# A change to a kernel

A Trainium2 kernel in Tile for eight cores. Each change is traced through the code before it is run; then its result is given, and at the end why.

## The inputs

From the reference program:

~~~python
D_MODEL = 2048
BATCH = 1
SEQ = 256
DEPTH = 1
DIFF_HEADS = 8
DIFF_HEAD_DIM = 64
DIFF_V_DIM = 2 * DIFF_HEAD_DIM
DIFF_WIDTH = DIFF_HEADS * DIFF_V_DIM
SWA_Q_HEADS = 16
SWA_KV_HEADS = 4
SWA_GROUP = SWA_Q_HEADS // SWA_KV_HEADS
SWA_HEAD_DIM = 64
SWA_WIDTH = SWA_Q_HEADS * SWA_HEAD_DIM
SWA_KV_WIDTH = SWA_KV_HEADS * SWA_HEAD_DIM
WINDOW = 128
Q_BLOCK = 128
D_FF = 5504
NORM_EPS = 1e-6
N_BRANCHES = 2
NEG_INF = -1e30
COL_SIZES = (DIFF_WIDTH, DIFF_WIDTH, DIFF_WIDTH, SWA_WIDTH, SWA_KV_WIDTH, SWA_KV_WIDTH, N_BRANCHES * D_MODEL)
IN_COLS = DIFF_WIDTH * 3 + SWA_WIDTH + 2 * SWA_KV_WIDTH + N_BRANCHES * D_MODEL
kernel_name = "hybrid_diffattn_swa_sink_gated_macaron"
_drawn_inputs = setup_float32
def setup_float32(seed: int = 0) -> dict:
    key = jax.random.key(0)
    ks = jax.random.split(key, 20)
    f32 = jnp.float32
    def w(k, shape, fan_in):
        return jax.random.normal(k, shape, f32) * (fan_in ** -0.5)
    def gain(k, dim):
        return 1.0 + 0.02 * jax.random.normal(k, (DEPTH, dim), f32)
    return {
        "x": jax.random.normal(ks[0], (BATCH, SEQ, D_MODEL), f32),
        "ffn1_norm_pre": gain(ks[1], D_MODEL),
        "ffn1_w_in": w(ks[2], (DEPTH, D_MODEL, 2 * D_FF), D_MODEL),
        "ffn1_w_out": w(ks[3], (DEPTH, D_FF, D_MODEL), D_FF),
        "ffn1_norm_post": gain(ks[4], D_MODEL),
        "mix_norm_pre": gain(ks[5], D_MODEL),
        "w_in": w(ks[6], (DEPTH, D_MODEL, IN_COLS), D_MODEL),
        "diff_lambda": 0.1 * jax.random.normal(ks[7], (DEPTH, 4, DIFF_HEAD_DIM), f32),
        "diff_subln": gain(ks[8], DIFF_V_DIM),
        "swa_sinks": 0.5 * jax.random.normal(ks[9], (DEPTH, SWA_Q_HEADS), f32),
        "w_branch_diff": w(ks[10], (DEPTH, DIFF_WIDTH, D_MODEL), DIFF_WIDTH),
        "w_branch_swa": w(ks[11], (DEPTH, SWA_WIDTH, D_MODEL), SWA_WIDTH),
        "w_out": w(ks[12], (DEPTH, D_MODEL, D_MODEL), D_MODEL),
        "mix_norm_post": gain(ks[13], D_MODEL),
        "ffn2_norm_pre": gain(ks[14], D_MODEL),
        "ffn2_w_in": w(ks[15], (DEPTH, D_MODEL, 2 * D_FF), D_MODEL),
        "ffn2_w_out": w(ks[16], (DEPTH, D_FF, D_MODEL), D_FF),
        "ffn2_norm_post": gain(ks[17], D_MODEL),
    }
def setup_float32(seed=0):
    import zlib
    import numpy as np
    out = dict(_drawn_inputs(seed))
    spreads = {}
    factors = {'ffn1_norm_pre': 3.036,
     'ffn1_norm_post': 4.606,
     'diff_subln': 11.218,
     'swa_sinks': 17.708,
     'mix_norm_post': 10.917,
     'ffn2_norm_pre': 18.579,
     'ffn2_norm_post': 117.278}
    for name, (base, spread) in spreads.items():
        noise = np.random.default_rng([zlib.crc32(name.encode()), seed]).standard_normal(out[name].shape)
        drawn = base * np.exp(spread * noise) if base else spread * noise
        out[name] = __import__('jax').numpy.asarray(drawn.astype(out[name].dtype))
    for name, factor in factors.items():
        out[name] = (out[name] * factor).astype(out[name].dtype)
    return out
def setup_inputs():
    return {k: jnp.asarray(v).astype(jnp.bfloat16) for k, v in setup_float32(0).items()}
~~~

## The kernel

This version passes the check below.

~~~python
import math
import numpy as np
import concourse.bass as bass
from concourse import mybir
BF = mybir.dt.bfloat16
F32 = mybir.dt.float32
ACT = mybir.ActivationFunctionType
OP = mybir.AluOpType
AX = mybir.AxisListType
ET = mybir.EngineType
P = 128
NKT = 16
def pos(k):
    return (k % 2) * 8 + k // 2
DFF = 688
NJ = 6
EPS = 1e-6
ALL8 = ("core_a", "core_b", "hbm")
def input_shard_spec():
    return {
        "ffn1_w_out": (None, ALL8, None),
        "ffn2_w_out": (None, ALL8, None),
        "w_branch_diff": (None, None, ALL8),
        "w_branch_swa": (None, None, ALL8),
        "w_out": (None, ALL8, None),
        "swa_sinks": (None, ALL8),
    }
def _dist_table():
    import ml_dtypes
    i = np.arange(P)[:, None]
    j = np.arange(P)[None, :]
    prev, diag = P + i - j, i - j
    far = 1e30
    own = np.where(diag >= 0, diag, far)
    return np.concatenate([prev, own, np.where(prev < 128, prev, far), own], 1).astype(ml_dtypes.bfloat16)
def _slopes():
    out = np.zeros((8, 4), np.float32)
    for r in range(8):
        out[r, 0] = -(2.0 ** (-8.0 * (r + 1) / 8))
        for h in range(2):
            out[r, 1 + h] = -np.float32(2.0 ** (-8.0 * (2 * r + h + 1) / 16))
    return out
def _consts_bf():
    import ml_dtypes
    c = np.zeros((P, 400), np.float32)
    c[:, 0:128] = np.eye(P)
    c[:, 128:256] = 1.0
    for p in range(P):
        c[p, 256 + p % 16] = 1.0
    e = np.zeros((P, 8, P), np.float32)
    for c_ in range(8):
        for p in range(P):
            e[p, c_, c_ * 16 + p % 16] = 1.0
    return np.concatenate([c[:, :272], e.reshape(P, 1024)], 1).astype(ml_dtypes.bfloat16)
def _own_sel():
    import ml_dtypes
    c = np.zeros((8, P, 16), np.float32)
    for r in range(8):
        for t in range(16):
            c[r, 16 * r + t, t] = 1.0
    return c.reshape(8 * P, 16).astype(ml_dtypes.bfloat16)
def kernel(tc, ins, outs):
    nc = tc.nc
    pid = nc.partition_id()
    out = outs[0]
    dist_d = nc.inline_tensor(_dist_table(), name="dist_tab")
    slope_d = nc.inline_tensor(_slopes(), name="slope_tab")
    cbf_d = nc.inline_tensor(_consts_bf(), name="const_bf")
    own_d = nc.inline_tensor(_own_sel(), name="own_sel")
    G8 = [list(range(8))]
    x = ins["x"]
    with (
        tc.sbuf_pool(name="per", bufs=1) as per,
        tc.sbuf_pool(name="wk", bufs=2) as wk,
        tc.psum_pool(name="ps", bufs=1) as ps,
        tc.manual_schedule(engines={ET.PE, ET.Activation, ET.DVE, ET.SP, ET.Pool}),
    ):
        def pa(dtype=F32):
            return ps.tile([P, 512 if dtype == F32 else 1024], dtype, tag="a", bufs=6, name="pa")
        def po(dtype=F32):
            return ps.tile([P, 512 if dtype == F32 else 1024], dtype, tag="o", bufs=2, name="po")
        loads = []
        def ld(out, in_, depth=None):
            d = nc.sync.dma_start(out=out, in_=in_)
            if depth is not None and len(loads) >= depth:
                tc.add_manual_dep(d.ins, loads[-depth].ins.name,
                                  mybir.DependencyInfo(mybir.DependencyClass.Sync, mybir.DependencyReason.DATA),
                                  reason="bounded load queue")
            loads.append(d)
        cbf = per.tile([P, 1296], BF, name="cbf")
        graw = per.tile([80, 128], BF, name="graw")
        xr = [per.tile([P, 2048], BF, name=f"xr{h}") for h in range(2)]
        W1 = [per.tile([P, 2, DFF], BF, name=f"w1_{k}") for k in range(NKT)]
        WR = per.tile([P, NKT, 2, 64], BF, name="wr")
        W2 = [per.tile([P, 2048], BF, name=f"w2_{j}") for j in range(NJ)]
        bias = per.tile([P, 3, 256], F32, name="bias")
        own = per.tile([P, 16], BF, name="own")
        dist = per.tile([P, 2, 256], BF, name="dist")
        slopes = per.tile([P, 4], F32, name="slopes")
        subln = per.tile([P, 128], BF, name="subln")
        lamr = per.tile([P, 256], BF, name="lamr")
        snk = per.tile([P, 2], BF, name="snk")
        WM = [per.tile([P, 4, 1152], BF, name=f"wm{g}") for g in range(4)]
        WO = per.tile([P, 2, 2048], BF, name="wo")
        gains = per.tile([P, 96], F32, name="gains")
        gperm = per.tile([P, 96], F32, name="gperm")
        gpp = per.tile([P, 2, 16], F32, name="gpp")
        gfin = per.tile([P, 256], BF, name="gfin")
        XT = [per.tile([P, NKT, P], BF, name=f"xt{h}") for h in range(2)]
        RB = [per.tile([P, P], F32, name=f"rb{h}") for h in range(2)]
        RR0 = [per.tile([P, 1], F32, name=f"rr{h}") for h in range(2)]
        XRES = [per.tile([P, NKT, 16], F32, name=f"xres{h}") for h in range(2)]
        identf = per.tile([P, P], F32, name="identf")
        onesf = per.tile([P, P], F32, name="onesf")
        modf = per.tile([P, P], F32, name="modf")
        cst = per.tile([P, 4], F32, name="cst")
        KT = per.tile([P, 2, 2, P], BF, name="kt_all")
        QZ = [per.tile([P, 4, P], BF, name=f"qz{h}") for h in range(2)]
        VV = per.tile([P, 2, 192], BF, name="vv")
        GT = [per.tile([P, 4, P], F32, name=f"gt{h}") for h in range(2)]
        RCV = [per.tile([P, 2048], BF, name=f"rcv{h}") for h in range(2)]
        HB = [per.tile([P, 2048], BF, name=f"hb{h}") for h in range(2)]
        OBT = [per.tile([P, 2048], BF, name=f"ob{h}") for h in range(2)]
        RBX = [[per.tile([P, P], F32, name=f"rbx{s}{h}") for h in range(2)] for s in range(2)]
        OB = [t[:].rearrange("p (r f) -> p r f", r=8) for t in OBT]
        FB = HB
        YP = xr
        WB = [XT[i][:].rearrange("p k t -> p (k t)").rearrange("p (r c) -> p r c", r=8) for i in range(2)]
        ident, ones, sel = cbf[:, 0:128], cbf[:, 128:256], cbf[:, 256:272]
        selc = cbf[:, 272:1296].rearrange("p (c m) -> p c m", c=8)
        wz = WO[:, 0, 0:512]
        nc.vector.memset(wz, 0.0)
        def warm(n):
            o = po()
            for _ in range(n):
                nc.tensor.matmul(o[:], wz[:, 0:P], wz, start=True, stop=True)
        def warm2():
            o = po()
            for _ in range(2):
                nc.tensor.matmul(o[:, 0:256], ident, cbf[:, 0:256], start=True, stop=True)
        nc.scalar.dma_start(out=graw[0:16, :], in_=ins["ffn1_norm_pre"][0, :].rearrange("(k d) -> k d", k=16))
        ld(cbf[:, 0:272], cbf_d[:, 0:272])
        for q in range(2):
            ld(xr[0][:, q * 1024:(q + 1) * 1024], x[0, 0:128, q * 1024:(q + 1) * 1024])
        for i, n in enumerate(["ffn1_norm_post", "mix_norm_pre", "mix_norm_post", "ffn2_norm_pre"]):
            nc.scalar.dma_start(out=graw[16 * i + 16:16 * i + 32, :], in_=ins[n][0, :].rearrange("(k d) -> k d", k=16))
        nc.scalar.preload_act_table_set("natural_log_exp_and_others")
        HT = [per.tile([P, NJ, P], BF, name=f"ht{h}") for h in range(2)]
        nc.gpsimd.memset(WR[:, :, :, 48:64], 0.0)
        nc.gpsimd.memset(W2[5][:, :], 0.0)
        for h in range(2):
            nc.gpsimd.memset(HT[h][:, 5, :], 0.0)
        for h in range(2):
            nc.gpsimd.memset(QZ[h][:].rearrange("p a t -> p (a t)"), 0.0)
        def load_w1(name, depth, mid=None):
            src = ins[name][0].rearrange("k (g c) -> k g c", g=2)
            for k in range(NKT):
                if depth is None:
                    ld(W1[k][:], src[k * P:(k + 1) * P, :, bass.ds(pid * DFF, DFF)])
                else:
                    for g in range(2):
                        ld(W1[k][:, g, :], src[k * P:(k + 1) * P, g, bass.ds(pid * DFF, DFF)], depth(k))
                if mid and k in mid:
                    mid[k]()
        def pack_rem(k):
            nc.gpsimd.tensor_copy(WR[:, k, :, 0:48], W1[k][:, :, 640:DFF])
        def load_w2(name, depth):
            w = 1024 if depth is None else 512
            for q in range(2048 // w):
                for j in range(NJ):
                    n = min(P, DFF - j * P)
                    cs = slice(q * w, q * w + w)
                    ld(W2[j][:n, cs], ins[name][0, j * P:j * P + n, cs], depth)
        def load_x1():
            ld(xr[1][:], x[0, 128:256, :])
            ld(own[:], own_d[bass.ds(pid * P, P), :])
        load_w1("ffn1_w_in", None, {1: load_x1})
        load_w2("ffn1_w_out", None)
        wi = ins["w_in"][0]
        half = pid // 2
        D, DG, DB = 6, 6, 5
        def load_small():
            ld(slopes[:], slope_d[bass.ds(pid, 1), :].broadcast_to([P, 4]))
            ld(dist[:].rearrange("p a b -> p (a b)"), dist_d[:, :])
        def load_qkv():
            for g in range(4):
                if g == 2:
                    load_small()
                rows = wi[g * 512:(g + 1) * 512, :].rearrange("(k p) c -> p k c", p=P)
                for k in range(4):
                    n = 4 if g < 2 else 2
                    for s in range(0, 4, n):
                        ld(WM[g][:, k, 128 * s:128 * (s + n)].rearrange("p (s c) -> p s c", s=n),
                           rows[:, k, 1024 * s:1024 * (s + n)].rearrange("p (s c) -> p s c", s=n)[:, :, bass.ds(pid * 128, 128)], 4 if g < 2 else 6)
                for s in range(2):
                    ld(WM[g][:, :, 512 + 64 * s:576 + 64 * s], rows[:, :, bass.ds(half * 64 + (4096 + 256 * s), 64)], D)
        def load_gates():
            for s in range(2):
                for g in range(4):
                    rows = wi[g * 512:(g + 1) * 512, :].rearrange("(k p) c -> p k c", p=P)
                    for k in range(0, 4, 2):
                        ld(WM[g][:, k:k + 2, 640 + 256 * s:896 + 256 * s],
                           rows[:, k:k + 2, bass.ds(pid * 256 + (4608 + 2048 * s), 256)], DG)
        def load_branch():
            for i, n in enumerate(["w_branch_diff", "w_branch_swa"]):
                for q in range(4):
                    ld(WB[i][:, 2 * q:2 * q + 2, :], ins[n][0, 256 * q:256 * q + 256, :].rearrange("(k p) c -> p k c", p=P), DB)
            for q in range(4):
                for j in range(2):
                    ld(WO[:, j, q * 512:(q + 1) * 512], ins["w_out"][0, j * P:(j + 1) * P, q * 512:(q + 1) * 512], DB)
        def load_late_small():
            ld(cbf[:, 272:1296], cbf_d[:, 272:1296], D)
            for c in range(8):
                ld(gfin[16 * c:16 * c + 16, :], ins["ffn2_norm_post"][0:1, 256 * c:256 * c + 256].broadcast_to([16, 256]), D)
        load_qkv()
        ld(lamr[:], ins["diff_lambda"].rearrange("o a d -> o (a d)").broadcast_to([P, 256]))
        ld(snk[:], ins["swa_sinks"][0:1, :].broadcast_to([P, 2]))
        ld(subln[:], ins["diff_subln"][0:1, :].broadcast_to([P, 128]))
        load_gates()
        GN = {n: i for i, n in enumerate(["pre1", "post1", "prem", "postm", "pre2"])}
        G1 = gains[:, 0:16]
        def gq(n):
            return gperm[:, 16 * GN[n]:16 * GN[n] + 16]
        for i, v in enumerate([EPS, math.log(0.5), math.log(0.8)]):
            nc.vector.memset(cst[:, i:i + 1], v)
        LB = {1.0: 0.0, 0.5: cst[:, 1:2], 0.8: cst[:, 2:3]}
        def rpow(dst, src, n, post):
            nc.scalar.activation(dst, src, ACT.Ln, bias=cst[:, 0:1], scale=1.0 / n)
            nc.scalar.activation(dst, dst, ACT.Exp, bias=LB[post], scale=-0.5)
        def sigm(dst, src):
            nc.vector.tensor_scalar(src, src, -43.0, None, OP.max)
            nc.scalar.activation(dst, src, ACT.Exp, scale=-1.0)
            nc.scalar.activation(dst, dst, ACT.Ln, bias=1.0)
            nc.scalar.activation(dst, dst, ACT.Exp, scale=-1.0)
        warm(7)
        gp = po(BF)
        nc.tensor.transpose(gp[:, 0:16], graw[0:16, :], ident[0:16, 0:16])
        nc.vector.tensor_copy(gains[:, 0:16], gp[:, 0:16])
        def gains_rest():
            gp = po(BF)
            nc.tensor.transpose(gp[:, 0:80], graw[:], ident[0:80, 0:80])
            nc.vector.tensor_copy(gains[:, 16:80], gp[:, 16:80])
            nc.vector.tensor_copy(gperm[:, 0:80].rearrange("p (n j c) -> p n j c", n=5, j=2), gains[:, 0:80].rearrange("p (n c j) -> p n j c", n=5, j=2))
            nc.vector.tensor_tensor(gpp[:, 0, :], gq("post1"), gq("prem"), OP.mult)
            nc.vector.tensor_tensor(gpp[:, 1, :], gq("postm"), gq("pre2"), OP.mult)
        def stage0_t(h):
            for q in range(2):
                tp = po(BF)
                for k in range(8):
                    kk = q * 8 + k
                    nc.tensor.transpose(tp[:, k * P:(k + 1) * P], xr[h][:, kk * P:(kk + 1) * P], ident)
                for q2 in range(2):
                    ks = slice(q * 8 + q2 * 4, q * 8 + q2 * 4 + 4)
                    nc.vector.tensor_tensor(
                        XT[h][:, ks, :], tp[:, q2 * 512:(q2 + 1) * 512].rearrange("p (k t) -> p k t", k=4),
                        G1[:, ks].unsqueeze(2).broadcast_to([P, 4, P]), OP.mult)
        def stage0_ss(h):
            ss = wk.tile([P, 1], F32, name="ss0")
            nc.scalar.activation(WO[:, h, :], xr[h][:], ACT.Square, accum_out=ss[:])
            rpow(RR0[h][:], ss[:], 2048, 1.0)
            return ss
        def stage0_s(h):
            dg = wk.tile([P, P], F32, tag="dg", bufs=1, name="dg")
            nc.vector.tensor_scalar(dg[:], identf[:], RR0[h][:], None, OP.mult)
            rp = po()
            nc.tensor.matmul(rp[:, 0:128], onesf[:], dg[:], start=True, stop=True)
            nc.scalar.copy(RB[h][:], rp[:, 0:128])
            op_ = po()
            for k in range(NKT):
                nc.tensor.matmul(op_[:, pos(k) * 16:(pos(k) + 1) * 16], xr[h][:, k * P:(k + 1) * P], own[:], start=True, stop=True)
            nc.scalar.copy(XRES[h][:].rearrange("p k t -> p (k t)"), op_[:, 0:256])
        class FfnIn:
            def __init__(self, h, xsrc):
                self.x = xsrc
                self.hT = HT[h]
                self.b = [pa() for _ in range(3)]
            def k(self, k):
                for t in range(10):
                    nc.tensor.matmul(
                        self.b[t // 4][:, (t % 4) * P:(t % 4 + 1) * P], W1[k][:, t % 2, (t // 2) * P:(t // 2 + 1) * P], self.x(k),
                        start=(k == 0 and t % 4 == 0), stop=(k == NKT - 1), skip_group_check=True)
            def rem(self):
                for k in range(NKT):
                    nc.tensor.matmul(self.b[2][:, 2 * P:3 * P], WR[:, k].rearrange("p g c -> p (g c)"), self.x(k),
                                     start=False, stop=(k == NKT - 1), skip_group_check=True)
            def silu(self, rb):
                hT = self.hT
                parts = []
                for b in range(2):
                    v = self.b[b][:].rearrange("p (j g t) -> p j g t", j=2, g=2)
                    parts.append((v[:, :, 0, :], v[:, :, 1, :], hT[:, 2 * b:2 * b + 2, :], P, 2))
                v = self.b[2][:].rearrange("p (j t) -> p j t", j=4)
                parts.append((v[:, 0:1, :], v[:, 1:2, :], hT[:, 4:5, :], P, 1))
                parts.append((v[0:48, 2:3, :], v[64:112, 2:3, :], hT[0:48, 5:6, :], 48, 1))
                def fin(i, g1, th):
                    gg, uu, hh, n, c = parts[i]
                    nc.vector.tensor_tensor(th[:n], th[:n], g1[:n], OP.mult)
                    nc.vector.tensor_tensor(hh, uu, th[:n], OP.mult)
                prev = None
                gs = wk.tile([P, 4, P], F32, tag="k2a", bufs=1, name="gs")
                ts = wk.tile([P, 4, P], F32, tag="k2b", bufs=1, name="ts")
                for i, (gg, uu, hh, n, c) in enumerate(parts):
                    if i < 2:
                        g1, th = gs[:, 2 * i:2 * i + 2, :], ts[:, 2 * i:2 * i + 2, :]
                    else:
                        g1 = wk.tile([P, c, P], F32, tag=f"g1{i}", bufs=1, name="g1")
                        th = wk.tile([P, c, P], F32, tag=f"th{i}", bufs=1, name="th")
                    nc.vector.tensor_tensor(g1[:n], gg, rb[:n, :].unsqueeze(1).broadcast_to([n, c, P]), OP.mult)
                    sigm(th[:n], g1[:n])
                    if prev:
                        fin(*prev)
                    prev = (i, g1, th)
                    yield
                fin(*prev)
                yield
        with tc.collective(replica_groups=G8, shared_outs=[t[:] for t in [*RCV, *HB, *OBT, *RBX[0], *RBX[1]]], sems=26) as cc:
            sems = list(cc.sems)
            def send(dst, src, **kw):
                s = sems.pop(0)
                inc = cc.remote_dma_broadcast_einops(dst, src, remote_sem=s, **kw)
                cc.wait_inc(s, inc, acquire=[dst])
            RRX = {}
            def project(h, lhs, rhs, nk, rr, alloc, dve=True):
                yp = YP[h]
                sc = rr if rr is not None else 1.0
                for c in range(8):
                    cs = slice(c * 256, c * 256 + 256)
                    o = alloc()
                    for j in range(nk):
                        nc.tensor.matmul(o[:, 0:256], lhs(j), rhs(j)[:, cs], start=(j == 0), stop=(j == nk - 1))
                        if j < nk - 1:
                            yield
                    if c % 2 == 0 and dve:
                        nc.vector.tensor_scalar(yp[:, cs], o[:, 0:256], sc, None, OP.mult)
                    else:
                        RRX["ev", h] = nc.scalar.mul(yp[:, cs], o[:, 0:256], sc)
                    if c in (5, 7):
                        hs = slice(0, 1536) if c == 5 else slice(1536, 2048)
                        send(RCV[h][:, hs], yp[:, hs], rearrange="R (S p) f -> S (R p) f")
                    yield
            def ffn_out(h, hT, rr):
                return project(h, lambda j: hT[:, j, :], lambda j: W2[j][:, :], NJ, rr, pa)
            def colsum(src):
                sq = wk.tile([P, 256], BF, tag="sq", name="sq")
                nc.scalar.activation(sq[:], src, ACT.Square)
                return sq
            def colsum_mm(sq):
                sp = po()
                for k in range(NKT):
                    nc.tensor.matmul(sp[:, 0:16], ones, sq[:, k * 16:(k + 1) * 16], start=(k == 0), stop=(k == NKT - 1))
                return sp
            def b16(v):
                return v.unsqueeze(1).broadcast_to([P, NKT, 16])
            def bk(v):
                return v.unsqueeze(2).broadcast_to([P, NKT, 16])
            def chain(s, h, post, pre, scale):
                rcv = RCV[h]
                xgp = wk.tile([P, NKT, 16], F32, tag="xgp", name="xgp")
                nc.gpsimd.tensor_tensor(xgp[:], XRES[h][:], bk(gq(pre)), OP.mult)
                q3 = wk.tile([P, NKT, 3, 16], BF, tag="q3", bufs=1, name="q3")
                nc.gpsimd.tensor_tensor(q3[:, :, 2, :], XRES[h][:], XRES[h][:], OP.mult)
                yield
                yt = po()
                for k in range(NKT):
                    nc.tensor.matmul(yt[:, pos(k) * 16:(pos(k) + 1) * 16], rcv[:, k * P:(k + 1) * P], sel, start=True, stop=True)
                y3 = yt[:, 0:256].rearrange("p (k t) -> p k t", k=NKT)
                sq = colsum(yt[:, 0:256])
                yield
                yg = wk.tile([P, NKT, 16], F32, tag="yg", bufs=1, name="yg")
                nc.vector.tensor_tensor(yg[:], y3, bk(gpp[:, s, :]), OP.mult)
                yx = wk.tile([P, NKT, 16], F32, tag="yx", bufs=1, name="yx")
                nc.vector.tensor_tensor(yx[:], y3, bk(gq(post)), OP.mult)
                yield
                sp = colsum_mm(sq)
                r = wk.tile([P, 16], F32, tag="r", name="r")
                rpow(r[:], sp[:, 0:16], 2048, scale)
                nc.vector.tensor_tensor(yg[:], yg[:], b16(r[:]), OP.mult)
                hn = wk.tile([P, NKT, 16], BF, tag="hn", name="hn")
                nc.vector.tensor_tensor(hn[:], yg[:], xgp[:], OP.add)
                send(HB[h][:].rearrange("p (r f) -> p r f", r=8), hn[:].rearrange("p k t -> p (k t)"), repeat="R p f -> S p R f")
                yield
                nc.scalar.activation(q3[:, :, 1, :], yx[:], ACT.Square)
                nc.vector.tensor_tensor(q3[:, :, 0, :], yx[:], XRES[h][:], OP.mult)
                yield
                s3 = po()
                for k in range(NKT):
                    nc.tensor.matmul(s3[:, 0:48], ones, q3[:, k].rearrange("p a t -> p (a t)"), start=(k == 0), stop=(k == NKT - 1))
                sm = wk.tile([P, P], F32, tag="dg", bufs=1, name="sm")
                nc.scalar.copy(sm[:, 0:48], s3[:, 0:48])
                u = wk.tile([P, 16], F32, tag="u", name="u")
                nc.gpsimd.tensor_tensor(u[:], sm[:, 16:32], r[:], OP.mult)
                nc.gpsimd.tensor_tensor(u[:], u[:], sm[:, 0:16], OP.add)
                nc.gpsimd.tensor_tensor(u[:], u[:], sm[:, 0:16], OP.add)
                nc.gpsimd.tensor_tensor(u[:], u[:], r[:], OP.mult)
                nc.gpsimd.tensor_tensor(u[:], u[:], sm[:, 32:48], OP.add)
                nc.gpsimd.tensor_scalar(u[:], u[:], 0.0, None, OP.max)
                r2 = wk.tile([P, 16], F32, tag="r2", name="r2")
                rpow(r2[:], u[:], 2048, 1.0)
                send(RBX[s][h][:].rearrange("p (r f) -> p r f", r=8), r2[:], repeat="R p f -> S p R f")
                nc.gpsimd.tensor_tensor(yx[:], yx[:], b16(r[:]), OP.mult)
                nc.gpsimd.tensor_tensor(XRES[h][:], yx[:], XRES[h][:], OP.add)
                yield
                rp = po()
                nc.tensor.matmul(rp[:, 0:1], RBX[s][h][0:1, :], onesf[0:1, 0:1], start=True, stop=True)
                rr = wk.tile([P, 2], F32, tag=f"rrx{s}", name="rr")
                nc.scalar.copy(rr[:, 0:1], rp[:, 0:1])
                nc.scalar.mul(rr[:, 1:2], rp[:, 0:1], 0.125)
                RRX[s, h] = rr
                yield
            def final_res(h):
                xt = pa()
                for j in range(2):
                    nc.tensor.transpose(xt[:, j * P:(j + 1) * P], XRES[h][:, j * 8:(j + 1) * 8, :].rearrange("p k t -> p (k t)"), identf[:])
                xf = wk.tile([P, NKT, 16], F32, tag="xgp", name="xf")
                nc.scalar.copy(xf[:].rearrange("p k t -> p (k t)"), xt[:, 0:256])
                return xf
            OUTC = ((0, 6), (6, 8))
            def final_norm(h, xf):
                rcv = RCV[h]
                yt = pa()
                for c in range(8):
                    nc.tensor.matmul(yt[:, 0:256], selc[:, c, :], rcv[:, c * 256:(c + 1) * 256], start=(c == 0), stop=(c == 7))
                jq = wk.tile([P, 256], BF, tag="sq", name="jq")
                sf = wk.tile([P, 1], F32, tag="sf", name="sf")
                RRX["sq", h] = nc.scalar.activation(jq[:], yt[:, 0:256], ACT.Square, accum_out=sf[:])
                yg = wk.tile([P, 256], F32, tag="yg", bufs=1, name="ygf")
                nc.vector.tensor_tensor(yg[:], yt[:, 0:256], gfin[:], OP.mult)
                yield
                sp = pa()
                nc.tensor.matmul(sp[:, 0:1], modf[:], sf[:], start=True, stop=True)
                r = wk.tile([P, 1], F32, tag="rf", name="rf")
                rpow(r[:], sp[:, 0:1], 2048, 0.5)
                xff = xf[:].rearrange("p k t -> p (k t)")
                xo = wk.tile([P, 256], BF, tag="xo", name="xo")
                nc.vector.scalar_tensor_tensor(xo[:], yg[:], r[:], xff, OP.mult, OP.add)
                for q in range(2):
                    c0, c1 = OUTC[q]
                    send(FB[h][:, c0 * 256:c1 * 256], xo[16 * c0:16 * c1, :], repeat="R (c t) f -> S (R t) (c f)", sizes={"c": c1 - c0})
                    if h == 1:
                        store(1, q)
                yield
            def store(h, q, after=None):
                cs = slice(OUTC[q][0] * 256, OUTC[q][1] * 256)
                d = nc.sync.dma_start(out=out[0, h * P:(h + 1) * P, cs], in_=FB[h][:, cs])
                if after is not None:
                    tc.add_manual_dep(d.ins, after.ins.name,
                                      mybir.DependencyInfo(mybir.DependencyClass.Sync, mybir.DependencyReason.DATA),
                                      reason="store behind the last exchange")
            def hsrc(h):
                return lambda k: HB[h][:].rearrange("p (r f) -> p r f", r=8)[:, :, pos(k) * 16:(pos(k) + 1) * 16]
            def wm(k):
                return WM[k // 4][:, k % 4, :]
            def mix_unit(o, col, h):
                hs = hsrc(h)
                for k in range(NKT):
                    nc.tensor.matmul(o, wm(k)[:, col:col + P], hs(k), start=(k == 0), stop=(k == NKT - 1))
                    if k == 7:
                        yield
            QV = {}
            def qkv_k(h):
                hs = hsrc(h)
                kk, qq, v = pa(), pa(), pa()
                QV[h] = kk
                cols = [(kk, 0, 128), (qq, 0, 0), (kk, P, 512), (qq, P, 384), (v, 0, 256)]
                for k in range(NKT):
                    for t, o, c in cols:
                        nc.tensor.matmul(t[:, o:o + P], wm(k)[:, c:c + P], hs(k), start=(k == 0 and o == 0), stop=(k == NKT - 1), skip_group_check=True)
                    if k < NKT - 1:
                        yield
                vt = wk.tile([P, 2, P], BF, tag="vt", name="vt")
                QV[h, 3] = vt
                for c in range(4):
                    ps_ = slice(64 * (c % 2), 64 * (c % 2) + 64)
                    nc.scalar.copy(QZ[h][ps_, c, :], qq[ps_, (c // 2) * P:(c // 2 + 1) * P])
                nc.scalar.copy(vt[:, 0, :], v[:, 0:128])
                yield
            def k_evac(h):
                kk = QV[h]
                rb = RBX[0][h]
                nc.vector.tensor_tensor(KT[:, 0, h, :], kk[:, 0:P], rb[:], OP.mult)
                nc.vector.tensor_tensor(KT[0:64, 1, h, :], kk[0:64, P:2 * P], rb[0:64, :], OP.mult)
                nc.vector.tensor_tensor(KT[64:128, 1, h, :], kk[0:64, P:2 * P], rb[0:64, :], OP.mult)
                nc.vector.tensor_copy(QV[h, 3][64:128, 1, :], kk[64:128, P:2 * P])
            def v_tr(h):
                vt = QV[h, 3]
                vp = po(BF)
                nc.tensor.transpose(vp[:, 0:P], vt[:, 0, :], ident)
                nc.tensor.transpose(vp[:, P:P + 64], vt[64:128, 1, :], ident[64:128, 64:128])
                nc.scalar.mul(VV[:, h, :], vp[:, 0:192], RRX[0, h][:, 0:1])
            GP = {}
            def gates(h):
                hs = hsrc(h)
                for q in range(2):
                    g = pa()
                    GP[h, q] = g
                    for k in range(NKT):
                        for i in range(2):
                            c = 640 + (2 * q + i) * P
                            nc.tensor.matmul(g[:, i * P:(i + 1) * P], wm(k)[:, c:c + P], hs(k), start=(k == 0 and i == 0), stop=(k == NKT - 1), skip_group_check=True)
                        if k % 4 == 3:
                            yield
            def g_mul(h, q):
                rbb = RBX[0][h][:].unsqueeze(1).broadcast_to([P, 2, P])
                gt = GT[h][:, 2 * q:2 * q + 2, :]
                nc.vector.tensor_tensor(gt, GP[h, q][:, 0:2 * P].rearrange("p (a t) -> p a t", a=2), rbb, OP.mult)
                nc.vector.tensor_scalar(gt, gt, -43.0, None, OP.max)
            def g_sig(h, order):
                f = ((ACT.Exp, dict(scale=-1.0)), (ACT.Ln, dict(bias=1.0)), (ACT.Exp, dict(scale=-1.0)))
                n = [0, 0]
                for q in order:
                    gt = GT[h][:, 2 * q:2 * q + 2, :]
                    nc.scalar.activation(gt, gt, f[n[q]][0], **f[n[q]][1])
                    n[q] += 1
                    yield
            def attention(h):
                W = P * (h + 1)
                nb = h + 1
                bs = slice(256 - W, 256)
                pp = wk.tile([P, 4, 256], BF, tag="k2a", bufs=1, name="pp")
                den = wk.tile([P, 4], F32, tag="den", name="den")
                nm = wk.tile([P, 4], F32, tag="nm", name="nm")
                for br in range(2):
                    s = pa()
                    s3 = s[:, 0:2 * W].rearrange("p (c k) -> p c k", c=2)
                    kk = KT[:, br, 0:nb, :].rearrange("p b t -> p (b t)")
                    for c in range(2):
                        nc.tensor.matmul(s3[:, c, :], QZ[h][:, 2 * br + c, :], kk, start=True, stop=True)
                    sb = wk.tile([P, 2, 256], F32, tag="sb", name="sb")
                    bb = bias[:, 0:1, bs].broadcast_to([P, 2, W]) if br == 0 else bias[:, 1:3, bs]
                    nc.vector.scalar_tensor_tensor(sb[:, :, 0:W], s3, RRX[0, h][:, 1:2], bb, OP.mult, OP.add)
                    nmb = nm[:, 2 * br:2 * br + 2]
                    nc.vector.tensor_reduce(nmb, sb[:, :, 0:W], axis=AX.X, op=OP.max, negate=True)
                    if br == 1:
                        nc.vector.tensor_tensor(nmb, nmb, nsnk[:], OP.min)
                        es = wk.tile([P, 2], F32, tag="es", name="es")
                        nc.vector.tensor_tensor(es[:], snkf[:], nm[:, 2:4], OP.add)
                    yield
                    for c in range(2):
                        i = 2 * br + c
                        nc.scalar.activation(pp[:, i, 0:W], sb[:, c, 0:W], ACT.Exp, bias=nm[:, i:i + 1], accum_out=den[:, i:i + 1])
                    if br == 1:
                        nc.scalar.activation(es[:], es[:], ACT.Exp)
                    yield
                tp = [None, None]
                aT = wk.tile([P, 8, P], BF, tag="k2b", bufs=1, name="aT")
                n = 2 * nb * P
                for br in range(2):
                    tp = pa(BF)
                    for c in range(2):
                        for b in range(nb):
                            o = (c * nb + b) * P
                            nc.tensor.transpose(tp[:, o:o + P], pp[:, 2 * br + c, b * P:(b + 1) * P], ident)
                    dst = aT[:, 2 * br * nb:2 * (br + 1) * nb, :].rearrange("p a t -> p (a t)")
                    if br == 0:
                        nc.vector.tensor_copy(dst, tp[:, 0:n])
                    else:
                        nc.scalar.copy(dst, tp[:, 0:n])
                        nc.vector.tensor_tensor(den[:, 2:4], den[:, 2:4], es[:], OP.add)
                        rec = wk.tile([P, 4], F32, tag="rec", name="rec")
                        nc.vector.reciprocal(rec[:], den[:])
                        nc.vector.tensor_tensor(rec[:, 1:2], rec[:, 1:2], nlam[:], OP.mult)
                    yield
                o = po()
                for c in range(4):
                    lo, hi, vs = ((0, 128, slice(0, 128)), (128, 256, slice(0, 128)), (256, 320, slice(128, 192)), (320, 384, slice(128, 192)))[c]
                    for b in range(nb):
                        nc.tensor.matmul(o[:, lo:hi], aT[:, c * nb + b, :], VV[:, b, vs], start=(b == 0), stop=(b == nb - 1))
                yield
                t1 = wk.tile([P, P], F32, tag="t1", bufs=1, name="t1")
                nc.scalar.mul(t1[:], o[:, 128:256], rec[:, 1:2])
                od = wk.tile([P, P], F32, tag="od", bufs=1, name="od")
                nc.vector.scalar_tensor_tensor(od[:], o[:, 0:128], rec[:, 0:1], t1[:], OP.mult, OP.add)
                jk = wk.tile([P, P], F32, tag="jk", bufs=1, name="jk")
                so = wk.tile([P, 1], F32, tag="so", name="so")
                nc.scalar.activation(jk[:], od[:], ACT.Square, accum_out=so[:])
                on = wk.tile([P, 256], BF, tag="on", name="on")
                for c in range(2):
                    nc.vector.tensor_scalar(on[:, 128 + 64 * c:192 + 64 * c], o[:, 256 + 64 * c:320 + 64 * c], rec[:, 2 + c:3 + c], None, OP.mult)
                yield
                ro = wk.tile([P, 1], F32, tag="ro", name="ro")
                rpow(ro[:], so[:], 128, 0.8)
                nc.vector.scalar_tensor_tensor(on[:, 0:128], od[:], ro[:], subln[:], OP.mult, OP.mult)
                yield
                tq = po(BF)
                for c in range(2):
                    nc.tensor.transpose(tq[:, c * P:(c + 1) * P], on[:, c * P:(c + 1) * P], ident)
                oT = wk.tile([P, 256], BF, tag="oT", name="oT")
                nc.vector.tensor_copy(oT[:], tq[:, 0:256])
                send(OB[h], oT[:], repeat="R p f -> S p R f")
                yield
            ZT = {}
            def branch(h, alloc):
                b = alloc()
                for br in range(2):
                    for m in range(2):
                        i = 2 * br + m
                        for r in range(8):
                            nc.tensor.matmul(b[:, i * P:(i + 1) * P], WB[br][:, r, m * P:(m + 1) * P],
                                             OB[h][:, r, br * P:(br + 1) * P], start=(r == 0), stop=(r == 7))
                zz = wk.tile([P, 2, 256], F32, tag="sb", name="zz")
                nc.vector.tensor_tensor(zz[:].rearrange("p a t -> p (a t)"), b[:], GT[h][:].rearrange("p a t -> p (a t)"), OP.mult)
                zT = wk.tile([P, 2, P], BF, tag="zT", name="zT")
                nc.vector.tensor_tensor(zT[:].rearrange("p a t -> p (a t)"), zz[:, 0, :], zz[:, 1, :], OP.add)
                ZT[h] = zT
            def w_out(h, alloc, dve=True):
                return project(h, lambda j: ZT[h][:, j, :], lambda j: WO[:, j, :], 2, None, alloc, dve)
            def drain(g):
                for _ in g:
                    pass
            def adv(g, n=1):
                for _ in range(n):
                    next(g)
            stage0_t(0)
            nc.vector.tensor_copy(identf[:], ident)
            nc.vector.tensor_copy(onesf[:], ones)
            stage0_ss(0)
            fa = FfnIn(0, lambda k: XT[0][:, k, :])
            fb = FfnIn(1, lambda k: XT[1][:, k, :])
            for k in range(NKT):
                pack_rem(k)
            for k in range(10):
                fa.k(k)
                if k == 1:
                    stage0_t(1)
                    stage0_ss(1)
                if k == 6:
                    stage0_s(0)
                if k == 7:
                    gains_rest()
                if k == 9:
                    stage0_s(1)
                if k >= 2:
                    fb.k(k - 2)
            for k in range(10, NKT):
                fa.k(k)
            fa.rem()
            drain(fa.silu(RB[0]))
            for k in range(8, NKT):
                fb.k(k)
            fb.rem()
            load_branch()
            load_w1("ffn2_w_in", lambda k: 4 if k < 7 else 3)
            oA = ffn_out(0, fa.hT, RR0[0][:])
            sB = fb.silu(RB[1])
            adv(sB, 2)
            adv(oA, 12)
            adv(sB, 1)
            adv(oA, 12)
            adv(sB, 2)
            adv(oA, 24)
            cA = chain(0, 0, "post1", "prem", 0.5)
            next(cA)
            lamf = per.tile([P, 2, 64], F32, name="lamf")
            lv = lamr[:].rearrange("p (a b d) -> p a b d", a=2, b=2)
            lam2 = per.tile([P, 2], F32, name="lam2")
            lame = per.tile([P, 2], F32, name="lame")
            nlam = per.tile([P, 1], F32, name="nlam")
            snkf = per.tile([P, 2], F32, name="snkf")
            nsnk = per.tile([P, 2], F32, name="nsnk")
            def make_bias():
                for i in range(3):
                    nc.gpsimd.tensor_scalar(bias[:, i, :], dist[:, min(i, 1), :], slopes[:, i:i + 1], None, OP.mult)
            def small_consts():
                nc.vector.tensor_tensor(lamf[:], lv[:, :, 0, :], lv[:, :, 1, :], OP.mult)
                nc.vector.tensor_reduce(lam2[:], lamf[:], axis=AX.X, op=OP.add)
                nc.scalar.activation(lame[:], lam2[:], ACT.Exp)
                nc.vector.scalar_tensor_tensor(nlam[:], lame[:, 1:2], -0.2, lame[:, 0:1], OP.add, OP.subtract)
                nc.vector.tensor_copy(snkf[:], snk[:])
                nc.vector.tensor_scalar(nsnk[:], snk[:], -1.0, None, OP.mult)
                nc.vector.tensor_copy(modf[:].rearrange("p (c t) -> p c t", c=8), sel.unsqueeze(1).broadcast_to([P, 8, 16]))
            def run(seq):
                for w in seq.split():
                    n, _, c = w.partition("*")
                    for _ in range(int(c or 1)):
                        st = STEP[n]
                        if callable(st):
                            st()
                        else:
                            next(st)
            oB = ffn_out(1, fb.hT, RR0[1][:])
            cB = chain(0, 1, "post1", "prem", 0.5)
            cA1 = chain(1, 0, "postm", "pre2", 1.0)
            cB1 = chain(1, 1, "postm", "pre2", 1.0)
            def tail_loads():
                load_w2("ffn2_w_out", DB)
                load_late_small()
            F = {}
            def fstep(h):
                if h not in F:
                    F[h] = [FfnIn(h, hsrc(h)), 0]
                f = F[h]
                f[0].k(f[1])
                if h == 0 and f[1] < 10:
                    pack_rem(f[1])
                f[1] += 1
            def pack_rest():
                for k in range(10, NKT):
                    pack_rem(k)
            STEP = dict(
                oB=oB, cA=cA, cB=cB, cA1=cA1, cB1=cB1, W2=tail_loads, consts=small_consts,
                qA=qkv_k(0), qB=qkv_k(1), aA=attention(0), aB=attention(1), gA=gates(0), gB=gates(1),
                kA=lambda: k_evac(0), kB=lambda: k_evac(1),
                vA=lambda: v_tr(0), vB=lambda: v_tr(1),
                mA0=lambda: g_mul(0, 0), mA1=lambda: g_mul(0, 1), mB0=lambda: g_mul(1, 0), mB1=lambda: g_mul(1, 1),
                eA=g_sig(0, (0, 1, 0, 1, 0, 1)), eB=g_sig(1, (0, 1, 0, 1, 0, 1)), wm=warm2, pack=pack_rest, bias=make_bias,
                brA=lambda: branch(0, pa), brB=lambda: branch(1, po),
                wA=w_out(0, pa), wB=w_out(1, pa),
                fa=lambda: fstep(0), fb=lambda: fstep(1),
            )
            run("""
                oB*17 cA cA oB*5 cA cA oB*26 cA W2 cB
                bias qA*10 cB cB wm qA*2 cB wm qA*4 cA
                kA consts wm aA*4 gA*2 qB*2 gA aA vA qB aA qB aA cB gA*2 aA gA*2 aA gA aA cB mA0 mA1 eA*6 qB*9 brA qB*3
                kB cB wA*16 aB aB gB*2 aB gB*2 cA1 cA1 cA1 aB aB cA1 aB vB gB*2 aB aB aB gB*2 fa*2 aB cA1 mB0 mB1 eB*6
                fa*2 cA1 fa*2 brB fa wB*16 cB1 cA1
                fa*2 cB1 cB1 pack fa cB1 fa*2 cB1 cB1 fa*4
            """)
            assert F[0][1] == NKT
            fa, fb, nb = F[0][0], FfnIn(1, hsrc(1)), 0
            fa.rem()
            drain(fa.silu(RBX[1][0]))
            for k in range(nb, NKT):
                fb.k(k)
                if k == 4:
                    run("cB1")
            fb.rem()
            oA = ffn_out(0, fa.hT, RRX[1, 0][:, 0:1])
            sB = fb.silu(RBX[1][1])
            adv(sB, 2)
            adv(oA, 12)
            adv(sB, 1)
            adv(oA, 12)
            adv(sB, 2)
            drain(oA)
            xf0 = final_res(0)
            xf1 = final_res(1)
            oB = ffn_out(1, fb.hT, RRX[1, 1][:, 0:1])
            nA = final_norm(0, xf0)
            nB = final_norm(1, xf1)
            adv(oB, 14)
            next(nA)
            adv(oB, 6)
            next(nA)
            drain(oB)
            for q in range(2):
                store(0, q, RRX["ev", 1])
            next(nB)
            next(nB)
~~~

## The check

Each version is built for the chip and then run in the instruction-level simulator with its race detector on. The run must end, and the outputs must be finite and agree with the reference within bounds. A version can fail by a data race, a semaphore race, a deadlock, NaN or inf, wrong values, a read of memory that it has not written, or a refusal by the build. The simulator fills memory that was never written with NaN and refuses most reads of bytes that still belong to an earlier tile. Tile gives a tile its slot at its first write; tiles of one tag take their slots in the order in which the code first writes them, while other ready work may be reordered; a deadlock over slots is found when the kernel is built.

## Change 1, to the kernel above

~~~diff
--- before.py
+++ after.py
@@ -639,7 +639,7 @@
                 fb.k(k)
             fb.rem()
             load_branch()
-            load_w1("ffn2_w_in", lambda k: 4 if k < 7 else 3)
+            load_w1("ffn2_w_in", lambda k: 4 if k < 10 else 3)
             oA = ffn_out(0, fa.hT, RR0[0][:])
             sB = fb.silu(RB[1])
             adv(sB, 2)
@@ -660,13 +660,14 @@
             def make_bias():
                 for i in range(3):
                     nc.gpsimd.tensor_scalar(bias[:, i, :], dist[:, min(i, 1), :], slopes[:, i:i + 1], None, OP.mult)
+            def sink_consts():
+                nc.vector.tensor_copy(snkf[:], snk[:])
+                nc.vector.tensor_scalar(nsnk[:], snk[:], -1.0, None, OP.mult)
             def small_consts():
                 nc.vector.tensor_tensor(lamf[:], lv[:, :, 0, :], lv[:, :, 1, :], OP.mult)
                 nc.vector.tensor_reduce(lam2[:], lamf[:], axis=AX.X, op=OP.add)
                 nc.scalar.activation(lame[:], lam2[:], ACT.Exp)
                 nc.vector.scalar_tensor_tensor(nlam[:], lame[:, 1:2], -0.2, lame[:, 0:1], OP.add, OP.subtract)
-                nc.vector.tensor_copy(snkf[:], snk[:])
-                nc.vector.tensor_scalar(nsnk[:], snk[:], -1.0, None, OP.mult)
                 nc.vector.tensor_copy(modf[:].rearrange("p (c t) -> p c t", c=8), sel.unsqueeze(1).broadcast_to([P, 8, 16]))
             def run(seq):
                 for w in seq.split():
@@ -702,18 +703,18 @@
                 kA=lambda: k_evac(0), kB=lambda: k_evac(1),
                 vA=lambda: v_tr(0), vB=lambda: v_tr(1),
                 mA0=lambda: g_mul(0, 0), mA1=lambda: g_mul(0, 1), mB0=lambda: g_mul(1, 0), mB1=lambda: g_mul(1, 1),
-                eA=g_sig(0, (0, 1, 0, 1, 0, 1)), eB=g_sig(1, (0, 1, 0, 1, 0, 1)), wm=warm2, pack=pack_rest, bias=make_bias,
+                eA=g_sig(0, (0, 1, 0, 1, 0, 1)), eB=g_sig(1, (0, 1, 0, 1, 0, 1)), wm=warm2, pack=pack_rest, sink=sink_consts, bias=make_bias,
                 brA=lambda: branch(0, pa), brB=lambda: branch(1, po),
                 wA=w_out(0, pa), wB=w_out(1, pa),
                 fa=lambda: fstep(0), fb=lambda: fstep(1),
             )
             run("""
                 oB*17 cA cA oB*5 cA cA oB*26 cA W2 cB
-                bias qA*10 cB cB wm qA*2 cB wm qA*4 cA
-                kA consts wm aA*4 gA*2 qB*2 gA aA vA qB aA qB aA cB gA*2 aA gA*2 aA gA aA cB mA0 mA1 eA*6 qB*9 brA qB*3
+                bias qA*10 cB cB wm qA*2 cB qA*4 cA
+                kA wm aA*2 sink aA*2 gA*2 qB*2 gA aA vA consts qB aA qB aA cB gA*2 aA gA*2 aA gA aA cB mA0 mA1 eA*6 qB*9 brA qB*3
                 kB cB wA*16 aB aB gB*2 aB gB*2 cA1 cA1 cA1 aB aB cA1 aB vB gB*2 aB aB aB gB*2 fa*2 aB cA1 mB0 mB1 eB*6
-                fa*2 cA1 fa*2 brB fa wB*16 cB1 cA1
-                fa*2 cB1 cB1 pack fa cB1 fa*2 cB1 cB1 fa*4
+                fa*2 cA1 fa*2 brB fa*2 wB*16 cB1 cA1
+                fa*3 cB1 cB1 fa cB1 pack fa*2 cB1 fa*2
             """)
             assert F[0][1] == NKT
             fa, fb, nb = F[0][0], FfnIn(1, hsrc(1)), 0
@@ -721,7 +722,7 @@
             drain(fa.silu(RBX[1][0]))
             for k in range(nb, NKT):
                 fb.k(k)
-                if k == 4:
+                if k in (0, 5):
                     run("cB1")
             fb.rem()
             oA = ffn_out(0, fa.hT, RRX[1, 0][:, 0:1])
~~~

### Trace

1. The hunks, in order.
 - `load_w1("ffn2_w_in", lambda k: 4 if k < 10 else 3)`: the bounded-queue distance for `W1[7..9]` goes from 3 to 4.
 - `sink_consts` takes the writes of `snkf` and `nsnk` out of `small_consts`. `lamf`, `lam2`, `lame`, `nlam`, `modf` stay.
 - `STEP` gains `sink`.
 - Run line 2 loses one `wm` (a tile of tag "o"). Line 3 puts `sink` between the 2nd and 3rd `aA`, and `consts` after `vA`.
 - Lines 5 and 6 move two things: `fa` steps relative to `wB` and `cB1`, and `pack` (Pool, `WR` from `W1[10..15]`).
 - `if k in (0, 5)`: two `cB1` steps inside the second `fb` loop.

2. Load distance. For k=7, g=0 the dependency is now on `loads[-4]`, that is `W1[5]`, g=0; for k=9, g=1 it is on `W1[7]`, g=1; for k=10 it is 3 again. Could a transfer now land on bytes still being read? The edge only throttles the queue. Reads of the old `W1[k]` by `fb.k(k)` and by `pack_rem` are traced before this call and are tile accesses, so the write-after-read edge exists whatever the distance. The Trainium skill's page on DMA says that order comes only from completion semaphores; the tile edges supply those waits, and distances 4, 5 and 6 touch no shared buffer that 3 protected. All targets are separate `w1_{k}` tiles. Closed.

3. `snkf` and `nsnk`: who writes them before the first read? Steps of `attention(0)`: 1 = br 0 scores, 2 = br 0 exps, 3 = br 1 scores with `nsnk[:], OP.min` and `snkf[:], nm[:, 2:4]`, 4 = br 1 exps, 5 and 6 = transposes, 7 = PV, 8, 9, 10. `aA*2 sink aA*2` traces steps 1, 2, then the two DVE writes, then step 3. The writer precedes the reader on the same engine and in trace order, so a tracked edge exists. `snk` is loaded before the gates. `snk` in bf16 to F32 on DVE has the same operands as before. `attention(1)` reads them later. Closed by `aA*2 sink aA*2`.

4. `nlam`: the only read is `rec[:, 1:2], nlam[:], OP.mult` in step 6 (br 1 of the transpose loop). New order: `aA*4` in all gives 4; `gA*2 qB*2 gA aA` is step 5; `vA consts`; `qB aA` is step 6. So the write is traced one item before the read. On ACT the neighbours are the `VV` copy of `vA` before `lame`'s Exp and step 6's `nc.scalar.copy(dst, ...)` after it; `lame` waits on DVE `lam2`, which follows step 5's DVE copy, which needs PE transposes already traced. No backward wait. `modf` is first read in `final_norm`. Had `consts` gone one `aA` later, `nlam` would have been unwritten; it has not.

5. Generator counts, since an extra `next` would raise and a missing one would drop work.
 - `qA`: 10+2+4 = 16; `qkv_k` yields 15 times in the loop plus 1.
 - `qB`: 2+1+1+9+3 = 16.
 - `gA`: 2+1+2+2+1 = 8; `gates` yields 4 per q.
 - `aA`: 2+2+1+1+1+1+1+1 = 10.
 - `cB`: 1 on line 1, 3 on line 2, 2 on line 3, 1 on line 4 = 7; `chain` has 7 yields.
 - `fa`: 2 on line 4; 2+2+2 on line 5; 3+1+2+2 on line 6 = 16, so `assert F[0][1] == NKT` holds.
 - `cB1`: 1 on line 5, then 2+1+1 = 4 on line 6, then k=0 and k=5: 7 in all.

6. Removed `wm`. `warm2` writes a tile of tag "o" that nobody reads; the result is unused. Does dropping it leave a live tile in the two slots? Line 2 "o" users in order: `cB` step 2 `yt`, last read in step 3 by DVE; `wm`; `cB` step 4 `sp`, read by `rpow`; `cA` step 7 `rp`, read by ACT. Each reader is traced before the second tile after it is written: `yt` is read before `wm`, `sp` is read within step 4. Two slots suffice, closed.

7. The `fa` step moved ahead of `wB*16`. `fstep` k=7 reads `W1[7]` and `HB[0]`, and `pack_rem(7)` on Pool reads `W1[7]`. Could PE or Pool wait here for something behind it? `W1[7]`'s load waits for the first-FFN readers and earlier loads on SP; the loads before it include `load_branch` into `WB` (the `XT` storage) and `WO`, whose earlier readers all precede. None waits on `wB`. The tag "a" order does not change: `fa`'s three tiles are all first written at k=0, on line 4, before and after the change. `brB` uses `po`, and `wB` rotates through the other three slots.

8. `pack`. `fstep` packs k = 0..9; `pack_rest` packs 10..15. Line 6: `fa*3 cB1 cB1 fa cB1 pack` puts it after 2+6+4 = 12 `fa` steps, when 0..9 are already packed. `WR`'s reader is `fa.rem()`, after the run. All 16 slices are written before it. The previous readers of `WR` are in the first `fb.rem()`. On Pool, `pack` now sits after `cB1` step 4 and before step 6; its waits are on loads only, and those loads wait on nothing of `cB1`. Columns 48..63 keep their memset zeros.

9. `cB1` inside the `fb` loop. Line 5: step 1; line 6: steps 2, 3, then 4 (send into `HB[1]`), then 5 (squares and products into `q3`). `FfnIn(1, hsrc(1))` first reads `HB[1]` in `fb.k(0)`, after step 4's acquire. Then k=0 runs step 6 (`s3`, `r2`, send into `RBX[1][1]`) and k=5 runs step 7 (`rp`, `RRX[1, 1]`). Are the readers behind? `fb.silu(RBX[1][1])` comes after `fb.rem()`, and `RRX[1, 1]` is first looked up in `ffn_out(1, ...)` after that. Yes.

10. Tags held across the interleaved `fa.silu`. `yx` and `q3` have one slot each and live from steps 1 or 3 to step 6; of the `wk` tags `silu` writes only `k2a`, `k2b`, `g1{i}`, `th{i}`. `sm` takes tag "dg", whose previous holder is `cA1` step 6, already read. `s3` and `rp` are "o" tiles; `fb`'s accumulators are three "a" tiles. The Trainium skill's page on PSUM says that `first_mm` clears bits over the whole bank it writes, so a shared bank would spoil `fb`'s open sums; one tile fills a 2 KiB bank and two live tiles do not share one, so `s3`'s start after `fb.k(0)` leaves them alone.

11. Cross-core waits. PE order: `fb.k(0)`, `s3`, `fb.k(1..5)`, `rp`, which needs every core's `r2`. Each core's `r2` needs `s3`, ACT's copy (behind `fa.silu`, whose inputs PE has passed) and Pool's `u` ops. Nothing there follows `rp`, so no cycle. Semaphores: `sems.pop(0)` order near here stays `cB1` step 4, `cB1` step 6, then `oA`; the total is 12+8+2+4 = 26, matching `sems=26`.

12. Overwriting `HB[1]` remotely: step 4 needs `RCV[1]` from all cores, sent by `wB`, which needs `branch(1)`, hence `GT[1]` and thus that core's `gates(1)` and `qkv_k(1)` reads. The moves do not alter this chain.

13. Weighing: no fault was found. The riskiest new access is `nlam` in step 6 of `attention(0)`, closed by `vA consts qB aA`; next is `RRX[1, 1]` filled at k=5, closed by `oB = ffn_out(1, ...)` coming later. The forecast is a pass; what remains is unseen behaviour of the collective's wait placement.

Verdict before the run: it passes the check (chance of passing: 95 in 100).

### Result

The version passed the check.

## Why change 1 passed

A near version read memory that it had not written, or went out of bounds:

~~~text
concourse.bass_interp.WorkerFailure: Worker process crashed during simulation: 1 (exit code 1), 3 (exit code 1), 4 (exit code 1), 5 (exit code 1), 6 (exit code 1), 7 (exit code 1), 8 (exit code 1)
Worker 1 raised RuntimeError: Attempt to read data for sbuf tensor nlam_972 (id: 100) accessed memory that's uninitialized
(The other workers' errors are in this exception's `raised`, and on stderr.)
~~~

From that version to this one:

~~~diff
--- before.py
+++ after.py
@@ -712,5 +712,5 @@
                 oB*17 cA cA oB*5 cA cA oB*26 cA W2 cB
                 bias qA*10 cB cB wm qA*2 cB qA*4 cA
-                kA wm aA*2 sink aA*2 gA*2 qB*2 gA aA vA qB aA qB consts aA cB gA*2 aA gA*2 aA gA aA cB mA0 mA1 eA*6 qB*9 brA qB*3
+                kA wm aA*2 sink aA*2 gA*2 qB*2 gA aA vA consts qB aA qB aA cB gA*2 aA gA*2 aA gA aA cB mA0 mA1 eA*6 qB*9 brA qB*3
                 kB cB wA*16 aB aB gB*2 aB gB*2 cA1 cA1 cA1 aB aB cA1 aB vB gB*2 aB aB aB gB*2 fa*2 aB cA1 mB0 mB1 eB*6
                 fa*2 cA1 fa*2 brB fa*2 wB*16 cB1 cA1
~~~

The easiest place to break is `nlam`. `consts` used to stand right after `kA`, ahead of every `aA`; the change moves it into the middle of `attention(0)`.

That generator yields four times over the two branches. Its fifth step transposes branch 0. Its sixth transposes branch 1 and runs `nc.vector.tensor_tensor(rec[:, 1:2], rec[:, 1:2], nlam[:], OP.mult)`. The string `aA*2 sink aA*2` gives four steps, `gA aA` the fifth, and `vA consts qB aA` puts `small_consts` before the sixth.

The near version had `vA qB aA qB consts aA`: its sixth step came before `consts`. Its message, `nlam_972 ... accessed memory that's uninitialized`, names the tensor which that step reads. The two run strings differ only in the place of `consts`. The rule comes from the code and the message: a write traced after the read cannot supply it.

`nsnk` and `snkf` are needed earlier, in the third step; the split into `sink_consts` with `aA*2 sink aA*2` writes them in time. `modf` waits until `final_norm`.

The other moves close by counting: 16 `fa` steps, seven `cB1` steps, and `RRX[1, 1]` filled after `fb.k(5)`, before `ffn_out(1, ...)` looks it up.

The trace in hindsight. The forecast was right. Step 4 decided it: it placed the read of `nlam` in step 6 of `attention(0)` and noted that `consts` one `aA` later would fail, as the near version did.

Step 4 is false in "traced one item before the read": the order is `consts qB aA`, so the write is two items ahead.

Step 8 is false in "its waits are on loads only": `pack_rest` also rewrites `WR` slices that the first `fa.rem()` and `fb.rem()` read, so it must follow those matmuls too; they are traced long before.

The remaining doubt, the collective's wait placement, is settled by the pass for the simulator only; a chip was not run.

To carry over. When constants are moved into the middle of an interleaved generator schedule, count the yields to the exact step that reads each constant, and check that its writer's item stands before that step.
